# A change to a kernel

A Trainium2 kernel in raw Bass for eight cores. Each change is traced through the code before it is run; then its result is given, and at the end why.

## The inputs

From the reference program:

~~~python
D_MODEL = 1024
BATCH = 4
SEQ = 4096
DEPTH = 1
DEC_BATCH = 16
DEC_SEQ = 32
CHUNK = 64
GLA_HEADS = 4
GLA_DK = 128
GLA_DV = 256
GLA_KEY = GLA_HEADS * GLA_DK
GLA_VAL = GLA_HEADS * GLA_DV
GLA_RANK = 16
GLA_TAU = 16.0
CONV_DIM = D_MODEL
CONV_W = 3
D_FF = -(-8 * D_MODEL // (3 * 256)) * 256
N_MOD = 6
EPS = 1e-6
IN_SIZES = (GLA_KEY, GLA_KEY, GLA_VAL, GLA_VAL, GLA_RANK, CONV_DIM, CONV_DIM, CONV_DIM, D_MODEL, D_MODEL)
IN_DIM = sum(IN_SIZES)
def setup_inputs(seed: int = 0) -> dict:
    key = jax.random.key(seed)
    ks = jax.random.split(key, 24)
    f32 = jnp.float32
    D = D_MODEL
    def nrm(k, shape, scale):
        return jax.random.normal(k, shape, f32) * scale
    return {
        'x_prompt': nrm(ks[0], (BATCH, SEQ, D), 1.0),
        'x_sample': nrm(ks[1], (DEC_BATCH, DEC_SEQ, D), 1.0),
        'c_prompt': nrm(ks[2], (BATCH, D), 1.0),
        'c_sample': nrm(ks[3], (DEC_BATCH, D), 1.0),
        'state_gla': nrm(ks[4], (DEPTH, DEC_BATCH, GLA_HEADS, GLA_DK, GLA_DV), 0.5),
        'cache_conv': nrm(ks[5], (DEPTH, DEC_BATCH, CONV_W - 1, CONV_DIM), 1.0),
        'w_mod': nrm(ks[6], (DEPTH, D, N_MOD * D), 0.5 * D ** -0.5),
        'b_mod': nrm(ks[7], (DEPTH, N_MOD * D), 0.02),
        'norm1_g': 1.0 + nrm(ks[8], (DEPTH, D), 0.02),
        'w_in': nrm(ks[9], (DEPTH, D, IN_DIM), D ** -0.5),
        'w_alpha': nrm(ks[10], (DEPTH, GLA_RANK, GLA_KEY), GLA_RANK ** -0.5),
        'b_alpha': nrm(ks[11], (DEPTH, GLA_KEY), 0.02),
        'gla_norm_g': 1.0 + nrm(ks[12], (DEPTH, GLA_DV), 0.02),
        'w_gla_out': nrm(ks[13], (DEPTH, GLA_VAL, D), GLA_VAL ** -0.5),
        'conv_w': nrm(ks[14], (DEPTH, CONV_W, CONV_DIM), CONV_W ** -0.5),
        'conv_b': nrm(ks[15], (DEPTH, CONV_DIM), 0.02),
        'w_conv_out': nrm(ks[16], (DEPTH, CONV_DIM, D), CONV_DIM ** -0.5),
        'w_o': nrm(ks[17], (DEPTH, D, D), D ** -0.5),
        'norm2_g': 1.0 + nrm(ks[18], (DEPTH, D), 0.02),
        'w_ffn_in': nrm(ks[19], (DEPTH, D, 2 * D_FF), D ** -0.5),
        'w_ffn_out': nrm(ks[20], (DEPTH, D_FF, D), D_FF ** -0.5),
        'norm_f_g': 1.0 + nrm(ks[21], (D,), 0.02),
    }
~~~

## The kernel

This version passes the check below. Parts that the changes do not touch are left out, as marked.

~~~python
# ... lines 1 to 3 stand in the diff
import concourse.mybir as mybir
from concourse.bass_utils import run_bass_kernel_spmd
F32 = mybir.dt.float32
BF16 = mybir.dt.bfloat16
AF = mybir.ActivationFunctionType
ALU = mybir.AluOpType
AX = mybir.AxisListType
D = 1024
KT = 8
IN_DIM = 8208
DFF = 2816
NH = 4
EPS = 1e-6
O_Q, O_K, O_V, O_G, O_A, O_CB, O_CC, O_CH, O_GA, O_GB = 0, 512, 1024, 2048, 3072, 3088, 4112, 5136, 6160, 7184
# ... lines 18 to 21 left out
TM = 2112
TX = 2114
GRP = [(0, 512), (512, 384), (896, 384), (1280, 384), (1664, 448)]
NG = 5
GTILES = [[0, 1, 2, 3], [4, 5, 6], [7, 8, 9], [10, 11, 12], [13, 14, 15, 16]]
TGRP = [g for g in range(NG) for _ in GTILES[g]]
NPB = 4
FM_PARTS = [("q", 4), ("k", 4), ("cb", 8), ("cc", 8), ("ch", 8), ("ga", 8), ("gb", 8), ("go", 8), ("co", 8), ("f1", 44), ("md", 32)]
FM_OFF = {}
_o = 0
for _n, _c in FM_PARTS:
    FM_OFF[_n] = _o
    _o += _c
N_FM = _o
class Reg:
    __slots__ = ("name", "lw", "rd", "ov")
    def __init__(self, name):
        self.name = name
        self.lw = None
        self.rd = []
        self.ov = []
def overlap(a, b):
    a.ov.append(b)
    b.ov.append(a)
class Op:
    __slots__ = ("eng", "fn", "deps", "signal", "count", "dma", "dsem", "dval", "idx", "tag", "pos")
# ... lines 48 to 53 left out
        self.dma = dma
        self.dsem = None
        self.dval = 0
class Prog:
# ... lines 58 to 64 left out
    def op(self, eng, fn, reads=(), writes=(), dma=False, pe_acc=False):
# ... lines 66 to 116 left out
    def emit(self, nc, es, final_wait_eng="sp"):
        sems = {e: es.enter_context(nc.semaphore("s_" + e)) for e in self.ENGS}
        dsems = {e: [es.enter_context(nc.semaphore("d_%s%d" % (e, i))) for i in range(self.NDMA[e])]
# ... lines 120 to 164 left out
def build():
# ... lines 166 to 172 left out
    xp = din("xp", (NPB * 512, D))
# ... lines 174 to 178 left out
    wfm_d = din("wfm", (N_FM, 128, KT * 128))
    wa_d = din("wa", (128, KT * 16))
    w_mod = din("w_mod", (D, 6 * D))
    w_in = din("w_in", (D, IN_DIM))
    w_alpha = din("w_alpha", (16, 512))
# ... lines 184 to 195 left out
    cp_o = dout("cp", (2, D))
    ss_o = dout("ss", (2, NH, 128, 256))
    cs_o = dout("cs", (4, D))
    es = ExitStack()
    with es:
        def sb(name, shape, dt=F32):
            return es.enter_context(nc.sbuf_tensor("sb_" + name, list(shape), dt))
        NW = 13
        wring = sb("wring", (128, NW, 1024), BF16)
        wregs = [Reg("w%d" % i) for i in range(NW)]
        held = set()
        wctr = [0]
        A0 = 0
        C0 = KT * TX * 2
        B0 = 17 * 4096
        D0 = B0 + KT * TM * 2
# ... lines 212 to 215 left out
        def view(off, nbytes, dt=BF16):
            v = arena[:, off // 2:(off + nbytes) // 2]
            return v if dt == BF16 else v.bitcast(F32)
        def mreg(name, ranges, grp_):
            r = Reg(name)
            regions.append((r, ranges, grp_))
            return r
# ... lines 223 to 226 left out
        hT = view(A0, KT * TX * 2).rearrange("p (k t) -> p k t", k=KT)
        r_hT = fm_regs("hT", A0, KT, TX, GRP, "hT")
        r_hTh = mreg("hTh", [(A0 + (k * TX + TM) * 2, A0 + (k * TX + TX) * 2) for k in range(KT)], "hT")
# ... lines 230 to 246 left out
        actT = view(D0, 11 * TM * 2).rearrange("p (k t) -> p k t", k=11)
        r_act = fm_regs("act", D0, 11, TM, GRP, "act")
        def ring(name, off, nbytes, n, grp_, dt=BF16):
            vs, rs = [], []
            for i in range(n):
                vs.append(view(off + i * nbytes, nbytes, dt))
# ... lines 253 to 272 stand in the diff
            kdP.append(view(o_, 4096).rearrange("p (h t) -> p h t", h=NH))
            r_kdP.append([mreg("kdP%d_%d" % (i, h), [(o_ + h * 1024, o_ + (h + 1) * 1024)], "pre") for h in range(NH)])
        bcP, r_bcP = [], []
        for i in range(2):
# ... lines 277 to 283 stand in the diff
        bcM, r_bcM = ring("bcM", D0, TM * 4, 2, "gate", F32)
        aT = view(D0 + 40960, TM * 2)
        r_aT = [mreg("aT%d" % i, [(D0 + 40960 + c0 * 2, D0 + 40960 + (c0 + n) * 2)], "gate") for i, (c0, n) in enumerate([(i * 512, 512) for i in range(4)] + [(TP, 64)])]
        gsg, r_gsg = ring("gsg", D0, 2048, 17, "gsg")
        gB1 = view(D0 + 34816, 8192, F32).rearrange("p (a d) -> p a d", a=2)
        r_gB1 = [mreg("gB1_%d" % i, [(D0 + 34816 + i * 4096, D0 + 34816 + (i + 1) * 4096)], "gB1") for i in range(2)]
# ... lines 290 to 297 stand in the diff
        vtm, r_vtm = ring("vtm", U0 + 4096, 2048, 2, "gla")
        ojunk = view(U0 + 14336, 2048)
        r_ojunk = [mreg("ojunk%d" % h, [(U0 + 14336 + h * 512, U0 + 14336 + (h + 1) * 512)], "gla") for h in range(NH)]
        grow = view(U0, 8192, F32).rearrange("p (a d) -> p a d", a=2)
        r_grow = [mreg("grow%d" % i, [(U0 + i * 4096, U0 + (i + 1) * 4096)], "grow") for i in range(2)]
        ubr, r_ubr = ring("ubr", U0 + 8192, 2056, 2, "conv", F32)
        NU4 = 2 + GRP[4][1] - 64 + 34 * 2
# ... lines 305 to 310 stand in the diff
        r_gB2 = [mreg("gB2_%d" % i, [(U0 + 8192 + i * 4096, U0 + 8192 + (i + 1) * 4096)], "late") for i in range(2)]
        for ia in range(len(regions)):
            ra, rga, ga_ = regions[ia]
            for ib in range(ia + 1, len(regions)):
                rb, rgb, gb_ = regions[ib]
                if ga_ != gb_ and any(l1 < h2 and l2 < h1 for (l1, h1) in rga for (l2, h2) in rgb):
                    overlap(ra, rb)
        wa = sb("wa", (128, KT, 16), BF16); r_wa = Reg("wa")
        walpha = sb("walpha", (16, 512), BF16); r_walpha = Reg("walpha")
# ... lines 320 to 327 left out
        cTf = sb("cTf", (128, KT, 3)); r_cTf = Reg("cTf")
        cTb = sb("cTb", (128, KT, 3), BF16); r_cTb = Reg("cTb")
        modT = sb("modT", (128, 4, KT, 3)); r_modT = [Reg("modT%d" % i) for i in range(4)]
        consts = sb("consts", (128, 4)); r_consts = Reg("consts")
        onesb = sb("onesb", (128, 1), BF16); r_onesb = Reg("onesb")
        nbal = sb("nbal", (128, 4)); r_nbal = Reg("nbal")
# ... lines 334 to 340 stand in the diff
        rstdo = sb("rstdo", (128, 2, 4)); r_rstdo = [Reg("rstdo%d" % i) for i in range(2)]
        prevS = sb("prevS", (128, KT, 4)); r_prevS = Reg("prevS")
        ulastS = sb("ulastS", (128, KT, 4)); r_ulastS = Reg("ulastS")
        ulastP = sb("ulastP", (128, KT, 2)); r_ulastP = Reg("ulastP")
        aTp = sb("aTp", (16, 2, 512), BF16); r_aTp = [Reg("aTp%d" % i) for i in range(2)]
        NT4 = 4
        tmpB = sb("tmpB", (128, NT4, 512)); r_tmpB = [Reg("tmpB%d" % i) for i in range(NT4)]
        psum = es.enter_context(nc.psum_tensor("psum", [128, 8, 512], F32))
        r_ps = [Reg("ps%d" % i) for i in range(8)]
        ps_ctr = [0]
        def newbank():
            i = ps_ctr[0] % 8
            ps_ctr[0] += 1
            return i
# ... lines 355 to 360 left out
        def psf(b):
            return psum[:, b, :]
        def psf2(b):
            return psum[:, b:b + 2, :].rearrange("p a b -> p (a b)")
        def psb(b):
            return psum[:, b, :].bitcast(BF16)
        sel = sb("sel", (3, 2, 128)); r_sel = Reg("sel")
        ctr = {}
        def rot(name, n):
            i = ctr.get(name, 0) % n
            ctr[name] = ctr.get(name, 0) + 1
            return i
        def dma(eng, out, in_, reads, writes):
            return P.op(eng, lambda e: e.dma_start(out=out, in_=in_), reads=reads, writes=writes, dma=True)
        def act(out, in_, func, reads, writes, bias=None, scale=None, accum_out=None):
            kw = {}
            if bias is not None:
                kw["bias"] = bias
            if scale is not None:
                kw["scale"] = scale
            if accum_out is not None:
                kw["accum_out"] = accum_out
            return P.op("act", lambda e: e.activation(out=out, in_=in_, func=func, **kw), reads=reads, writes=writes)
        def tt(out, in0, in1, op, reads, writes, eng="dve"):
            return P.op(eng, lambda e: e.tensor_tensor(out=out, in0=in0, in1=in1, op=op), reads=reads, writes=writes)
        def ts(out, in0, s1, s2, op0, op1, reads, writes, eng="dve"):
            if s2 is None:
                return P.op(eng, lambda e: e.tensor_scalar(out=out, in0=in0, scalar1=s1, scalar2=None, op0=op0), reads=reads, writes=writes)
            return P.op(eng, lambda e: e.tensor_scalar(out=out, in0=in0, scalar1=s1, scalar2=s2, op0=op0, op1=op1), reads=reads, writes=writes)
        def stt(out, in0, scalar, in1, op0, op1, reads, writes, eng="dve"):
            return P.op(eng, lambda e: e.scalar_tensor_tensor(out=out, in0=in0, scalar=scalar, in1=in1, op0=op0, op1=op1), reads=reads, writes=writes)
        def cp(out, in_, reads, writes, eng="dve"):
            return P.op(eng, lambda e: e.tensor_copy(out=out, in_=in_), reads=reads, writes=writes)
        def mm(out, lhsT, rhs, start, stop, reads, writes):
            return P.op("pe", lambda e: e.matmul(out, lhsT=lhsT, rhs=rhs, start=start, stop=stop), reads=reads, writes=writes)
        def tr(out, in_, ident, reads, writes):
            return P.op("pe", lambda e: e.transpose(out=out, in_=in_, identity=ident), reads=reads, writes=writes)
        class W:
# ... lines 399 to 401 left out
            def lhs(self, k):
                return wring[:, self.s, k * 128:(k + 1) * 128]
            def row(self, c0, n):
                return wring[:, self.s, c0:c0 + n]
        def wslot():
            while True:
                s = wctr[0] % NW
# ... lines 409 to 417 stand in the diff
            dma("pool", wring[:, s, :], src, reads=[], writes=[wregs[s]])
            return W(s)
        def run(g):
            for _ in g:
                pass
        def interleave(*gens):
# ... lines 424 to 430 left out
        def merge(gens):
            lists = [g for g in gens if g is not None]
            while lists:
                for g in list(lists):
                    try:
                        next(g)
                    except StopIteration:
                        lists.remove(g)
        def spread(gens):
            todo = [[g, n, 0] for g, n in gens]
            while todo:
                e = min(todo, key=lambda x: (x[2] + 0.5) / x[1])
                try:
                    next(e[0])
                    e[2] += 1
                except StopIteration:
                    todo.remove(e)
        def chain(*gens):
            for g in gens:
                yield from g
# ... lines 451 to 460 left out
        cp(cTb[:], cTf[:], [r_cTf], [r_cTb])
        ts(nbal[:], vecs[:, V_BAL:V_BAL + 4], -1.0, None, ALU.mult, None, [r_vecs], [r_nbal])
        cp(identb[:], identf[:], [r_identf], [r_identb])
        def setup_late():
            dma("sp", rmask[:], rmask_d[:, :], [], [r_rmask])
            dma("sp", maskT[:], maskT_d[:, :], [], [r_maskT])
# ... lines 467 to 474 stand in the diff
                    u = wfm("md", pi * 8 + kk)
                    b = bank()
                    for k in range(KT):
# ... lines 478 to 483 stand in the diff
                    for s_ in range(3):
                        stt(modT[:, mi, :, s_], modT[:, mi, :, s_], 1.0, vecs[:, voff:voff + 8], ALU.add, ALU.mult,
                            [r_modT[mi], r_vecs], [r_modT[mi]])
        def mod_tm_gen():
            cp(sel[0:3, 0, :], identf[0:3, 0:1].broadcast_to([3, 128]), [r_identf], [r_sel])
            cp(sel[0:3, 1, 0:32], identf[0:3, 1:2].broadcast_to([3, 32]), [r_identf], [r_sel])
            cp(sel[0:3, 1, 32:64], identf[0:3, 2:3].broadcast_to([3, 32]), [r_identf], [r_sel])
            for six, gB, r_gB, bo in ((2, gB1, r_gB1, 0), (5, gB2, r_gB2, D)):
# ... lines 492 to 497 left out
                for hf in range(2):
                    tt(grow[0:3, 0, hf * 512:(hf + 1) * 512], psf(6 + hf)[0:3, :], grow[0:3, 1, hf * 512:(hf + 1) * 512], ALU.add, [r_ps[6 + hf], r_grow[1]], [r_grow[0]])
                yield
                for ty in range(2):
                    R = 128 if ty == 0 else 64
                    for hf in range(2):
                        b = 6 + hf
# ... lines 505 to 510 stand in the diff
            n = len(tiles)
# ... lines 512 to 519 stand in the diff
            yield
            for j, (xi, xo, R) in enumerate(srcs):
                act(xnP[xo][0:R, :], xin[xi][0:R, :], AF.Square, [r_xin[xi]], [r_xnP[xo], r_ssq[gi]], accum_out=ssq[0:R, gi * 4 + j:gi * 4 + j + 1])
                yield
            act(rstd[:, c0:c1], ssq[:, c0:c1], AF.Ln, [r_ssq[gi], r_consts], [r_rstd[gi]], scale=1.0 / D, bias=consts[:, 0:1])
            act(rstd[:, c0:c1], rstd[:, c0:c1], AF.Exp, [r_rstd[gi]], [r_rstd[gi]], scale=-0.5)
            yield
            for j, (xi, xo, R) in enumerate(srcs):
                ts(xnP[xo][0:R, :], xin[xi][0:R, :], rstd[0:R, c0 + j:c0 + j + 1], None, ALU.mult, None, [r_xin[xi], r_rstd[gi]], [r_xnP[xo]])
                if j % 2 == 1:
                    yield
        def norm_b(i, dst, dregs, col0):
# ... lines 532 to 534 left out
            for kp in range(4):
# ... lines 536 to 543 left out
                for kk in range(2):
                    k = kp * 2 + kk
                    runs = [(0, np_, 0)]
                    if ns:
                        runs += [(np_, 32, 1), (np_ + 32, 32, 2)]
                    for (c, n, seq) in runs:
# ... lines 550 to 556 stand in the diff
                yield
        def norm_t(i):
            if i < NPB:
                return norm_b(i, hTp[i % 3], r_hTp[i % 3], 0)
            g = i - NPB
# ... lines 562 to 568 stand in the diff
            st = pb % 2
            b = newbank()
            for k in range(KT):
                mm(psf(b)[0:16, :], wa[:, k, :], hTp[pb % 3][:, k, :], k == 0, k == KT - 1, [r_wa, r_hTp[pb % 3][k]], [r_ps[b]])
            cp(aTp[:, st, :], psf(b)[0:16, :], [r_ps[b]], [r_aTp[st]])
            yield
            for h in range(NH):
                ti = rot("tmpB", NT4)
                b = newbank()
                mm(psf(b), walpha[:, h * 128:(h + 1) * 128], aTp[:, st, :], True, True, [r_walpha, r_aTp[st]], [r_ps[b]])
                act(tmpB[:, ti, :], psf(b), AF.Exp, [r_ps[b], r_nbal], [r_tmpB[ti]], scale=-1.0, bias=nbal[:, h:h + 1])
                act(tmpB[:, ti, :], tmpB[:, ti, :], AF.Ln, [r_tmpB[ti], r_consts], [r_tmpB[ti]], bias=consts[:, 1:2])
                P.op("dve", lambda e, h=h, ti=ti: e.tensor_tensor_scan(out=bcP[st][:, h, :], data0=consts[:, 1:2].broadcast_to([128, 512]), data1=tmpB[:, ti, :],
# ... lines 582 to 589 stand in the diff
            for h in range(NH):
                b = newbank()
                for k in range(KT):
                    mm(psf(b), wk[h].lhs(k), hTp[pb % 3][:, k, :], k == 0, k == KT - 1, [wk[h].reg, r_hTp[pb % 3][k]], [r_ps[b]])
                ti = rot("tmpB", NT4)
# ... lines 595 to 636 stand in the diff
                    tr(psb(b)[:, k * 128:(k + 1) * 128], Gbf[h][:, k * 128:(k + 1) * 128], identb[:, :], [r_Gbf[h], r_identb], [r_ps[b]])
                tt(GT[:, :, h * 128:(h + 1) * 128], psb(b).rearrange("p (k d) -> p k d", k=KT), modT[:, 1, :, 0:1].broadcast_to([128, KT, 128]), ALU.mult,
                   [r_ps[b], r_modT[1]], [r_GT])
                yield
            b = newbank()
            ti = rot("tmpB", NT4)
# ... lines 643 to 658 left out
        def gate_a():
            for gi_, (c0, n) in enumerate(GRP):
                b = newbank()
                for k in range(KT):
                    mm(psf(b)[0:16, 0:n], wa[:, k, :], hT[:, k, c0:c0 + n], k == 0, k == KT - 1, [r_wa, r_hT[k][gi_]], [r_ps[b]])
                rg = [r_aT[i] for i, (a0, an) in enumerate(GG) if a0 < c0 + n and c0 < a0 + an]
                cp(aT[0:16, c0:c0 + n], psf(b)[0:16, 0:n], [r_ps[b]], rg)
                yield
        def gate_h(h):
            bi = h % 2
            for i, (c0, n) in enumerate(GG):
                ti = rot("tmpB", NT4)
                b = newbank()
                mm(psf(b)[:, 0:n], walpha[:, h * 128:(h + 1) * 128], aT[0:16, c0:c0 + n], True, True, [r_walpha, r_aT[i]], [r_ps[b]])
                act(tmpB[:, ti, 0:n], psf(b)[:, 0:n], AF.Exp, [r_ps[b], r_nbal], [r_tmpB[ti]], scale=-1.0, bias=nbal[:, h:h + 1])
                act(tmpB[:, ti, 0:n], tmpB[:, ti, 0:n], AF.Ln, [r_tmpB[ti], r_consts], [r_tmpB[ti]], bias=consts[:, 1:2])
                m0 = 0 if n == 512 else 512
                P.op("dve", lambda e, c0=c0, n=n, m0=m0, ti=ti: e.tensor_tensor_scan(out=bcM[bi][:, c0:c0 + n], data0=rmask[:, m0:m0 + n], data1=tmpB[:, ti, 0:n],
                                                                                     initial=0.0, op0=ALU.mult, op1=ALU.add),
                     reads=[r_rmask, r_tmpB[ti]], writes=[r_bcM[bi]])
                yield
            act(eb[:, h, 0:16], bcM[bi][:, 127:TP:128], AF.Exp, [r_bcM[bi]], [r_eb[h]], scale=-1.0 / 16)
            act(eb[:, h, 16:18], bcM[bi][:, TP + 31:TM:32], AF.Exp, [r_bcM[bi]], [r_eb[h]], scale=-1.0 / 16)
        def qk_h(h, wq, wk):
            bi = h % 2
            for w_, OUT, r_OUT, is_q in ((wq, qdT, r_qd, True), (wk, kdT, r_kd, False)):
                for gi_, (c0, n) in enumerate(GRP):
# ... lines 686 to 688 left out
                    ti = rot("tmpB", NT4)
# ... lines 690 to 697 left out
        def g_gen(wg):
            for t in range(17):
                c0, R = tile_cols(t)
                g_ = TGRP[t]
                for hf in range(2):
# ... lines 703 to 705 left out
                    ti = rot("tmpB", NT4)
# ... lines 707 to 711 left out
        def mbank():
            return [2, 3, 6, 7][rot("mbank", 4)]
        def gla_V(t, wv, hf):
            c0, R = tile_cols(t)
            g_ = TGRP[t]
            if hf == 0:
                gst[t]["vi"] = rot("vtm", 2)
            vi = gst[t]["vi"]
# ... lines 720 to 729 stand in the diff
            gst[t] = {"si": si}
            bA, bB = 4, 5
            for h in range(NH):
                mm(psf(bA)[0:R, h * R:(h + 1) * R], kdT[:, h, c0:c0 + R], qdT[:, h, c0:c0 + R], True, True, [r_kd[h][t], r_qd[h][t]], [r_ps[bA]])
            for h in range(NH):
                tr(psb(bB)[0:R, h * 128:(h + 1) * 128], kdT[:, h, c0:c0 + R], identb[:, :], [r_kd[h][t], r_identb], [r_ps[bB]])
            mk, r_mk = (maskT, r_maskT) if R == 128 else (maskS, r_maskS)
# ... lines 737 to 749 stand in the diff
            gst[t]["ob"] = [0, 1]
            for h in range(NH):
                bo = gst[t]["ob"][h // 2]
                ob = psf(bo)[:, (h % 2) * 256:(h % 2 + 1) * 256]
                mm(ob[0:R, :], sTm[si][0:R, h * R:(h + 1) * R], vtm[vi][0:R, h * 256:(h + 1) * 256], True, False, [r_sTm[si], r_vtm[vi]], [r_ps[bo]])
                if t < NPT:
                    mm(ob[0:R, :], qdT[:, h, c0:c0 + R], Sbf[:, h, :], False, True, [r_qd[h][t], r_Sbf[h]], [r_ps[bo]])
                else:
                    for s in range(2):
                        mm(ob[32 * s:32 * s + 32, :], qdT[:, h, c0 + 32 * s:c0 + 32 * s + 32], Sbfs[:, s, h, :], False, True,
                           [r_qd[h][t], r_Sbfs[s]], [r_ps[bo]])
        def gla_U(t):
            for h in range(NH):
                pv = psf(4 + h // 2)[:, (h % 2) * 256:(h % 2 + 1) * 256]
                if t == 0:
# ... lines 765 to 775 stand in the diff
            so = rot("so", 2)
            gst[t]["so"] = so
            for h in range(NH):
                if t < NPT - 1:
                    act(Sbf[:, h, :], S32[:, h, :], AF.Copy, [r_S32[h], r_eb[h]], [r_Sbf[h]], scale=eb[:, h, t:t + 1])
# ... lines 781 to 803 left out
        def gla_gen(wv):
# ... lines 805 to 808 left out
            for step in range(n + 3):
# ... lines 810 to 815 left out
                if a is not None:
                    gla_V(a, wv, 0)
                    yield
                    gla_V(a, wv, 1)
                    yield
                if b is not None:
# ... lines 822 to 829 stand in the diff
                        gla_U(b)
                    if d is not None:
                        gla_C(d)
                    yield
                    yield from gla_N(b)
# ... lines 835 to 839 left out
        def conv_gen(bank):
            n4 = GRP[4][1] - 64
            Us = ub4[:, 2 + n4:NU4].rearrange("p (s t) -> p s t", s=2)
            for c in range(KT):
# ... lines 844 to 897 left out
                for g in range(4):
                    cu(g)
                    cx, r_cx = taps(g)
                    yield
                    cv(g, cx, r_cx)
                    if g == 3:
                        cx, r_cx = taps(4)
# ... lines 905 to 919 stand in the diff
                for g, (c0, n) in enumerate(GRP):
                    prev = None
                    for i in range(2):
                        wg_, wy = ws[2 * i], ws[2 * i + 1]
                        bg = bank()
                        for k in range(KT):
                            mm(psf(bg)[:, 0:n], wg_.lhs(k), hT[:, k, c0:c0 + n], k == 0, k == KT - 1, [wg_.reg, r_hT[k][g]], [r_ps[bg]])
                        ti = rot("tmpB", NT4)
# ... lines 928 to 944 left out
        def wo_gen(wo, filler):
            xv = [xnb_[0], xnb_[1]] + [tmpB[:, i, :].bitcast(BF16) for i in range(2)]
            xg = [r_xnb[0], r_xnb[1], r_tmpB[0], r_tmpB[1]]
            st = {}
# ... lines 949 to 960 left out
            def stats(t):
# ... lines 962 to 964 left out
                xi = rot("xnb4", 4)
# ... lines 966 to 969 left out
            def scale(t):
                R = tile_cols(t)[1]
                xi, gi = st[t]
                ts(xv[xi][0:R, :], xres[0:R, t, :], rstd[0:R, gi * 4:gi * 4 + 1], None, ALU.mult, None, r_xres[t] + [r_rstd[gi]], [xg[xi]])
            def post(t):
                c0, R = tile_cols(t)
                g_ = TGRP[t]
                xi, gi = st[t]
                for (k0, nk, on_act) in ((0, 4, True), (4, 2, True), (6, 2, False)):
# ... lines 979 to 982 left out
                    for kk in range(nk):
                        k = k0 + kk
                        for (co, nn, seq) in ([(0, 128, 0)] if R == 128 else [(0, 32, 1), (32, 32, 2)]):
                            o_ = h2T[:, k, c0 + co:c0 + co + nn]
# ... lines 987 to 1004 left out
        def ffn1_gen(part):
            for j in range(11):
                jj = part * 11 + j
                w1, w2 = wfm("f1", jj), wfm("f1", 22 + jj)
                for g, (c0, n) in enumerate(GRP):
# ... lines 1010 to 1012 left out
                    ti = rot("tmpB", NT4)
# ... lines 1014 to 1019 left out
        def ffn2_gen(part):
# ... lines 1021 to 1026 left out
            st = {}
# ... lines 1028 to 1032 left out
            for t in range(17):
# ... lines 1034 to 1046 left out
                if part == 1:
                    gi = rot("ssq", 4)
                    sc = gi * 4
                    st[t] = gi
                    xi = rot("xnb", 2)
                    act(xnb_[xi][0:R, :], xres[0:R, t, :], AF.Square, r_xres[t], [r_xnb[xi], r_ssq[gi]], accum_out=ssq[0:R, sc:sc + 1])
                    act(rstd[0:R, sc:sc + 1], ssq[0:R, sc:sc + 1], AF.Ln, [r_ssq[gi], r_consts], [r_rstd[gi]], scale=1.0 / D, bias=consts[0:R, 0:1])
                    act(rstd[0:R, sc:sc + 1], rstd[0:R, sc:sc + 1], AF.Exp, [r_rstd[gi]], [r_rstd[gi]], scale=-0.5)
                yield
# ... lines 1056 to 1097 stand in the diff
            else:
                interleave(qk_h(h, wq[h], wk[h]), pre_final_a())
            if h + 2 < NH:
                wq.append(wfm("q", h + 2))
# ... lines 1102 to 1128 stand in the diff
        wo = [wrow(w_o[k * 128:(k + 1) * 128, :]) for k in range(KT)]
        f1 = ffn1_gen(0)
        run(wo_gen(wo, f1))
        run(f1)
        run(ffn2_gen(0))
        run(ffn1_gen(1))
# ... lines 1135 to 1142 left out
def prepare_inputs(ncores, x_prompt, x_sample, c_prompt, c_sample, state_gla, cache_conv, w_mod, b_mod, norm1_g,
# ... lines 1144 to 1170 left out
    parts = []
# ... lines 1172 to 1183 left out
    wfm = np.ascontiguousarray(np.concatenate(parts, axis=0))
    wa = np.ascontiguousarray(wi[:, O_A:O_A + 16].reshape(KT, 128, 16).transpose(1, 0, 2).reshape(128, KT * 16))
# ... lines 1186 to 1188 left out
    for c in range(ncores):
        sq, hf = c // 2, c % 2
# ... lines 1191 to 1202 left out
def assemble(ncores, res):
# ... lines 1204 to 1212 left out
    for c in range(ncores):
        r = res[c]
        sq, hf = c // 2, c % 2
# ... lines 1216 to 1232 left out
~~~

## The check

Each version is built for the chip and then run in the instruction-level simulator with its race detector on. The run must end, and the outputs must be finite and agree with the reference within bounds. A version can fail by a data race, a semaphore race, a deadlock, NaN or inf, wrong values, a read of memory that it has not written, or a refusal by the build. The simulator fills memory that was never written with NaN and refuses most reads of bytes that still belong to an earlier tile.

## Change 1, to the kernel above

~~~diff
--- before.py
+++ after.py
@@ -1,3 +1,4 @@
+import itertools
 import numpy as np
 from contextlib import ExitStack
 import concourse.bass as bass
@@ -253,20 +254,17 @@
                 rs.append(mreg("%s%d" % (name, i), [(off + i * nbytes, off + (i + 1) * nbytes)], grp_))
             return vs, rs
         xnP, r_xnP = ring("xnP", B0, 2048, 16, "pre")
-        for o_, n_ in ((C0, 3), (C0 + 30720, 1)):
+        for o_, n_ in ((C0, 3), (C0 + 30720, 2), (D0 + 16384, 2), (D0 + 37888, 4)):
             xa, xb = ring("xnQ%d" % o_, o_, 2048, n_, "pre")
             xnP, r_xnP = xnP + xa, r_xnP + xb
-        NXN = 20
         hTp, r_hTp = [], []
-        for i in range(3):
-            o_ = D0 + 21504 + i * 8192
-            hTp.append(view(o_, 8192).rearrange("p (k t) -> p k t", k=KT))
-            r_hTp.append([mreg("hTp%d_%d" % (i, k), [(o_ + k * 1024, o_ + (k + 1) * 1024)], "pre") for k in range(KT)])
+        for c_ in (1536, 512, 1024):
+            hTp.append(hT[:, :, c_:c_ + 512])
+            r_hTp.append([mreg("hTp%d_%d" % (c_, k), [(A0 + (k * TX + c_) * 2, A0 + (k * TX + c_ + 512) * 2)], "pre") for k in range(KT)])
         S32 = view(D0 + 34816, 4096, F32).rearrange("p (h v) -> p h v", h=NH)
         r_S32 = [mreg("S32_%d" % h, [(D0 + 34816 + h * 1024, D0 + 34816 + (h + 1) * 1024)], "gla") for h in range(NH)]
         Sbf = view(D0 + 38912, 2048).rearrange("p (h v) -> p h v", h=NH)
         r_Sbf = [mreg("Sbf_%d" % h, [(D0 + 38912 + h * 512, D0 + 38912 + (h + 1) * 512)], "gla") for h in range(NH)]
-        G32, r_G32 = ring("G32", C0 + 6144, 4096, NH, "pre", F32)
         kdP, r_kdP = [], []
         for i in range(2):
             o_ = C0 + 22528 + i * 4096
@@ -277,7 +275,7 @@
             o_ = D0 + i * 8192
             bcP.append(view(o_, 8192, F32).rearrange("p (h t) -> p h t", h=NH))
             r_bcP.append([mreg("bcP%d_%d" % (i, h), [(o_ + h * 2048, o_ + (h + 1) * 2048)], "pre") for h in range(NH)])
-        kdtmP, r_kdtmP = ring("kdtmP", D0 + 16384, 1024, 5, "pre")
+        kdtmP, r_kdtmP = ring("kdtmP", C0 + 6144, 1024, 16, "pre")
         GT = view(C0 + 6144, 8192).rearrange("p (k d) -> p k d", k=KT)
         r_GT = mreg("GT", [(C0 + 6144, C0 + 6144 + 8192)], "fin")
         Gbf, r_Gbf = ring("Gbf", C0 + 22528, 2048, NH, "fin")
@@ -290,8 +288,6 @@
         Sbfs = view(C0 + 17408, 4096).rearrange("p (s h v) -> p s h v", s=2, h=NH)
         r_Sbfs = [mreg("Sbfs%d" % s, [(C0 + 17408 + s * 2048, C0 + 17408 + (s + 1) * 2048)], "gla") for s in range(2)]
         s0s, r_s0s = ring("s0s", C0 + 21504, 4096, 2, "gla", F32)
-        Xs = view(C0 + 29696, 4096, F32)
-        r_X = mreg("X", [(C0 + 29696, C0 + 33792)], "gla")
         sTm, r_sTm = ring("sTm", D0 + 40960, 1024, 2, "gla")
         kdtm, r_kdtm = ring("kdtm", D0 + 43008, 1024, 2, "gla")
         ogb, r_ogb = ring("ogb", U0, 2048, 2, "gla")
@@ -305,6 +301,13 @@
         ub4 = view(U0 + 12304, NU4 * 4, F32)
         r_ub4 = mreg("ub4", [(U0 + 12304, U0 + 12304 + NU4 * 4)], "conv")
         xin, r_xin = ring("xin", U0, 4096, 4, "xin", F32)
+        xin2, r_xin2 = ring("xinB", D0 + 21504, 4096, 4, "xin", F32)
+        xin, r_xin = xin + xin2, r_xin + r_xin2
+        for s_ in (9, 11, 0):
+            xin.append(wring[:, s_:s_ + 2, :].rearrange("p a b -> p (a b)").bitcast(F32))
+            r_xin.append(Reg("xinW%d" % s_))
+            overlap(r_xin[-1], wregs[s_])
+            overlap(r_xin[-1], wregs[s_ + 1])
         xnb_, r_xnb = ring("xnb", U0, 2048, 2, "late")
         tmpA, r_tmpA = ring("tmpA", U0 + 4096, 2048, 2, "late", F32)
         gB2 = view(U0 + 8192, 8192, F32).rearrange("p (a d) -> p a d", a=2)
@@ -334,7 +337,6 @@
         ssq = sb("ssq", (128, 16)); r_ssq = [Reg("ssq%d" % i) for i in range(4)]
         rstd = sb("rstd", (128, 16)); r_rstd = [Reg("rstd%d" % i) for i in range(4)]
         nbP = sb("nbP", (128, 2, 4)); r_nbP = [Reg("nbP%d" % i) for i in range(2)]
-        deP = sb("deP", (128, 2, 4)); r_deP = [Reg("deP%d" % i) for i in range(2)]
         ksum = sb("ksum", (128, 4)); r_ksum = Reg("ksum")
         eb = sb("eb", (128, NH, 18)); r_eb = [Reg("eb%d" % h) for h in range(NH)]
         ssqo = sb("ssqo", (128, 2, 4)); r_ssqo = [Reg("ssqo%d" % i) for i in range(2)]
@@ -409,9 +411,9 @@
                 wctr[0] += 1
                 if s not in held:
                     return s
-        def wfm(part, i):
+        def wfm(part, i, after=()):
             s = wslot()
-            dma("pool", wring[:, s, :], wfm_d[FM_OFF[part] + i], reads=[], writes=[wregs[s]])
+            dma("pool", wring[:, s, :], wfm_d[FM_OFF[part] + i], reads=after, writes=[wregs[s]])
             return W(s)
         def wrow(src):
             s = wslot()
@@ -467,8 +469,7 @@
             dma("sp", maskS[:], maskS_d[:, :], [], [r_maskS])
             dma("sp", flag[:], flag_d[:, :], [], [r_flag])
             dma("sp", gn[:], gn_d[:, :], [], [r_gn])
-            dma("pool", wa[:], wa_d.rearrange("p (k c) -> p k c", c=16), [], [r_wa])
-            dma("pool", walpha[:], w_alpha[:, :], [], [r_walpha])
+        mdregs = []
         def mod_fm_gen(parts, bank=newbank):
             for (pi, six, mi) in parts:
                 for kk in range(8):
@@ -478,6 +479,7 @@
                         mm(psf(b)[:, 0:3], u.lhs(k), cTb[:, k, :], k == 0, k == KT - 1, [u.reg, r_cTb], [r_ps[b]])
                     col = V_BMOD + six * 8 + kk
                     ts(modT[:, mi, kk, :], psf(b)[:, 0:3], vecs[:, col:col + 1], None, ALU.add, None, [r_ps[b], r_vecs], [r_modT[mi]])
+                    mdregs.append(u.reg)
                     yield
                 if mi in (1, 3):
                     voff = V_N1 if mi == 1 else V_N2
@@ -505,6 +507,7 @@
                         mm(psf(b)[0:R, :], sel[0:3, ty, 0:R], grow[0:3, 0, hf * 512:(hf + 1) * 512], True, True, [r_sel, r_grow[0]], [r_ps[b]])
                         act(gB[0:R, ty, hf * 512:(hf + 1) * 512], psf(b)[0:R, :], AF.Copy, [r_ps[b]], [r_gB[ty]])
                     yield
+        xlast = [0]
         def norm_a(i, after=[]):
             tiles = blk_tiles(i)
             gi = rot("ssq", 4)
@@ -512,8 +515,9 @@
             c0, c1 = gi * 4, gi * 4 + n
             srcs = []
             for j, (src, R) in enumerate(tiles):
-                xi = rot("xin", 4)
-                xo = rot("xnP", NXN)
+                xi = 8 + j if i == NPB + NG - 2 else rot("xin", 8)
+                xlast[0] = xi
+                xo = rot("xnP", 16) if i < NPB else 16 + rot("xnM", 11)
                 dma("sp", xin[xi][0:R, :], src, after, [r_xin[xi]])
                 srcs.append((xi, xo, R))
             xts[i] = [(xo, R) for (_, xo, R) in srcs]
@@ -550,7 +554,7 @@
                         o_ = dst[:, k, col0 + c:col0 + c + n]
                         i_ = psb(b)[:, kk * 512 + c:kk * 512 + c + n]
                         rr = [r_ps[b], r_modT[1], r_modT[0]]
-                        if kp % 2 == 0:
+                        if kp == 0 or (kp == 2 and i % 2):
                             act(o_, i_, AF.Identity, rr, [dregs[k]], scale=modT[:, 1, k, seq:seq + 1], bias=modT[:, 0, k, seq:seq + 1])
                         else:
                             ts(o_, i_, modT[:, 1, k, seq:seq + 1], modT[:, 0, k, seq:seq + 1], ALU.mult, ALU.add, rr, [dregs[k]])
@@ -562,7 +566,7 @@
             return norm_b(i, hT, [r_hT[k][g] for k in range(KT)], GRP[g][0])
         def blk_tiles(i):
             if i < NPB:
-                return [(xp[(i * 4 + j) * 128:(i * 4 + j + 1) * 128, :], 128) for j in range(4)]
+                return [(xp[((NPB - 1 - i) * 4 + j) * 128:((NPB - 1 - i) * 4 + j + 1) * 128, :], 128) for j in range(4)]
             return [(xm[t * 128:(t + 1) * 128, :], 128) if t < NPT else (xs[:, :], 64) for t in GTILES[i - NPB]]
         xts = {}
         def pre_gate(pb):
@@ -582,8 +586,10 @@
                                                                         initial=0.0, op0=ALU.mult, op1=ALU.add),
                      reads=[r_consts, r_tmpB[ti]], writes=[r_bcP[st][h]])
                 yield
-            ts(nbP[:, st, :], bcP[st][:, :, 511], -1.0 / 16, None, ALU.mult, None, r_bcP[st], [r_nbP[st]])
-            act(deP[:, st, :], nbP[:, st, :], AF.Exp, [r_nbP[st]], [r_deP[st]])
+            if pb == 0:
+                ts(nbP[:, st, :], bcP[st][:, :, 511], -1.0 / 16, None, ALU.mult, None, r_bcP[st], [r_nbP[st]])
+            else:
+                stt(nbP[:, st, :], bcP[st][:, :, 511], -1.0 / 16, nbP[:, 1 - st, :], ALU.mult, ALU.add, r_bcP[st] + [r_nbP[1 - st]], [r_nbP[st]])
             yield
         def pre_keys(pb, wk):
             st = pb % 2
@@ -595,42 +601,35 @@
                 act(tmpB[:, ti, :], bcP[st][:, h, :], AF.Exp, [r_bcP[st][h], r_nbP[st]], [r_tmpB[ti]], scale=1.0 / 16, bias=nbP[:, st, h:h + 1])
                 tt(kdP[st][:, h, :], psf(b), tmpB[:, ti, :], ALU.mult, [r_ps[b], r_tmpB[ti]], [r_kdP[st][h]])
                 yield
-        def pre_state(pb):
+        def pre_ktm(pb):
             st = pb % 2
-            kts = []
             for t in range(4):
-                ki = rot("kdtmP", 5)
-                kts.append(ki)
+                ki = pb * 4 + t
                 b = newbank()
                 for h in range(NH):
                     tr(psb(b)[:, h * 128:(h + 1) * 128], kdP[st][:, h, t * 128:(t + 1) * 128], identb[:, :], [r_kdP[st][h], r_identb], [r_ps[b]])
-                act(kdtmP[ki], psb(b)[:, 0:512], AF.Copy, [r_ps[b]], [r_kdtmP[ki]])
-                if t % 2 == 1:
-                    yield
-            bk = newbank()
-            for h in range(NH):
-                for t in range(4):
-                    mm(psf(bk)[:, h:h + 1], kdtmP[kts[t]][:, h * 128:(h + 1) * 128], onesb[:, :], t == 0, t == 3, [r_kdtmP[kts[t]], r_onesb], [r_ps[bk]])
-            if pb == 0:
-                cp(ksum[:], psf(bk)[:, 0:4], [r_ps[bk]], [r_ksum])
-            else:
-                tt(ksum[:], ksum[:], deP[:, st, :], ALU.mult, [r_ksum, r_deP[st]], [r_ksum])
-                tt(ksum[:], psf(bk)[:, 0:4], ksum[:], ALU.add, [r_ps[bk], r_ksum], [r_ksum])
+                cp(kdtmP[ki], psb(b)[:, 0:512], [r_ps[b]], [r_kdtmP[ki]])
+                yield
+        def pre_state():
+            NT = NPB * 4
+            xs_ = [xts[j // 4][j % 4][0] for j in range(NT)]
             for h in range(NH):
                 b = newpair()
                 for hf in range(2):
-                    for t in range(4):
-                        xo = xts[pb][t][0]
-                        mm(psf(b + hf), kdtmP[kts[t]][:, h * 128:(h + 1) * 128], xnP[xo][:, hf * 512:(hf + 1) * 512], t == 0, t == 3,
-                           [r_kdtmP[kts[t]], r_xnP[xo]], [r_ps[b + hf]])
-                if pb == 0:
-                    cp(G32[h], psf2(b), [r_ps[b], r_ps[b + 1]], [r_G32[h]])
-                else:
-                    stt(G32[h], G32[h], deP[:, st, h:h + 1], psf2(b), ALU.mult, ALU.add, [r_G32[h], r_deP[st], r_ps[b], r_ps[b + 1]], [r_G32[h]])
-                yield
+                    for j in range(NT):
+                        mm(psf(b + hf), kdtmP[j][:, h * 128:(h + 1) * 128], xnP[xs_[j]][:, hf * 512:(hf + 1) * 512], j == 0, j == NT - 1,
+                           [r_kdtmP[j], r_xnP[xs_[j]]], [r_ps[b + hf]])
+                        if j % 8 == 7:
+                            yield
+                    (act(Gbf[h][:, hf * 512:(hf + 1) * 512], psf(b + hf), AF.Copy, [r_ps[b + hf]], [r_Gbf[h]]) if hf else
+                     cp(Gbf[h][:, hf * 512:(hf + 1) * 512], psf(b + hf), [r_ps[b + hf]], [r_Gbf[h]]))
+            b = newbank()
+            for h in range(NH):
+                for j in range(NT):
+                    mm(psf(b)[:, h:h + 1], kdtmP[j][:, h * 128:(h + 1) * 128], onesb[:, :], j == 0, j == NT - 1, [r_kdtmP[j], r_onesb], [r_ps[b]])
+            cp(ksum[:], psf(b)[:, 0:4], [r_ps[b]], [r_ksum])
+            yield
         def pre_final_a():
-            for h in range(NH):
-                act(Gbf[h], G32[h], AF.Copy, [r_G32[h]], [r_Gbf[h]])
             for h in range(NH):
                 b = newbank()
                 for k in range(KT):
@@ -720,10 +719,7 @@
             b = mbank()
             for k in range(KT):
                 mm(psf(b)[0:R, :], hT[:, k, c0:c0 + R], wv[k].row(hf * 512, 512), k == 0, k == KT - 1, [r_hT[k][g_], wv[k].reg], [r_ps[b]])
-            if hf == 0:
-                act(vtm[vi][0:R, 0:512], psf(b)[0:R, :], AF.Copy, [r_ps[b]], [r_vtm[vi]])
-            else:
-                cp(vtm[vi][0:R, 512:1024], psf(b)[0:R, :], [r_ps[b]], [r_vtm[vi]])
+            act(vtm[vi][0:R, hf * 512:(hf + 1) * 512], psf(b)[0:R, :], AF.Copy, [r_ps[b]], [r_vtm[vi]])
         def gla_A(t):
             c0, R = tile_cols(t)
             si = rot("sm", 2)
@@ -737,13 +733,13 @@
             tt(sTm[si][0:R, 0:NH * R].rearrange("p (h i) -> p h i", h=NH), psf(bA)[0:R, 0:NH * R].rearrange("p (h i) -> p h i", h=NH),
                mk[0:R, 0:R].unsqueeze(1).broadcast_to([R, NH, R]), ALU.mult, [r_ps[bA], r_mk], [r_sTm[si]])
             act(kdtm[si][0:R, :], psb(bB)[0:R, 0:512], AF.Copy, [r_ps[bB]], [r_kdtm[si]])
-        def gla_S(t, s):
+        def gla_S(t, s, bks=(4, 5)):
             R = tile_cols(t)[1]
             vi, si = gst[t]["vi"], gst[t]["si"]
             p0, p1 = (0, R) if s is None else (32 * s, 32 * s + 32)
             for h in range(NH):
-                mm(psf(4 + h // 2)[:, (h % 2) * 256:(h % 2 + 1) * 256], kdtm[si][p0:p1, h * 128:(h + 1) * 128], vtm[vi][p0:p1, h * 256:(h + 1) * 256], True, True,
-                   [r_kdtm[si], r_vtm[vi]], [r_ps[4 + h // 2]])
+                mm(psf(bks[h // 2])[:, (h % 2) * 256:(h % 2 + 1) * 256], kdtm[si][p0:p1, h * 128:(h + 1) * 128], vtm[vi][p0:p1, h * 256:(h + 1) * 256], True, True,
+                   [r_kdtm[si], r_vtm[vi]], [r_ps[bks[h // 2]]])
         def gla_O(t):
             c0, R = tile_cols(t)
             vi, si = gst[t]["vi"], gst[t]["si"]
@@ -765,11 +761,10 @@
                     tt(S32[:, h, :], S32[:, h, :], pv, ALU.add, [r_S32[h], r_ps[4 + h // 2]], [r_S32[h]])
                 else:
                     stt(S32[:, h, :], S32[:, h, :], eb[:, h, t - 1:t], pv, ALU.mult, ALU.add, [r_S32[h], r_eb[h], r_ps[4 + h // 2]], [r_S32[h]])
-        def gla_X(s):
-            X3 = Xs.rearrange("p (h v) -> p h v", h=NH)
-            tt(Xs, psum[:, 4:6, :].rearrange("p a b -> p (a b)"), s0s[s], ALU.add, [r_ps[4], r_ps[5], r_s0s[s]], [r_X])
-            for h in range(NH):
-                act(s0s[s][:, h * 256:(h + 1) * 256], X3[:, h, :], AF.Copy, [r_X, r_eb[h]], [r_s0s[s]], scale=eb[:, h, 16 + s:17 + s])
+        def gla_X(s, bks):
+            for h in range(NH):
+                stt(s0s[s][:, h * 256:(h + 1) * 256], psf(bks[h // 2])[:, (h % 2) * 256:(h % 2 + 1) * 256], eb[:, h, 16 + s:17 + s], s0s[s][:, h * 256:(h + 1) * 256],
+                    ALU.mult, ALU.add, [r_ps[bks[h // 2]], r_eb[h], r_s0s[s]], [r_s0s[s]])
             dma("sp", ss_o[s].rearrange("h p v -> p h v"), s0s[s].rearrange("p (h v) -> p h v", h=NH), [r_s0s[s]], [])
         def gla_N(t):
             R = tile_cols(t)[1]
@@ -822,8 +817,9 @@
                     if b == NPT:
                         gla_O(b)
                         for s in range(2):
-                            gla_S(b, s)
-                            gla_X(s)
+                            bks = (4, 5) if s == 0 else (mbank(), mbank())
+                            gla_S(b, s, bks)
+                            gla_X(s, bks)
                     else:
                         gla_S(b, None)
                         gla_O(b)
@@ -905,15 +901,16 @@
                     yield
                 cv(4, cx, r_cx)
                 yield
-        def cache_out(src, nrow, regs_src, dst):
+        def cache_out(src, nrow, regs_src, dst, bank):
             for half in range(2):
-                b = newbank()
+                b = bank()
                 for cc_ in range(4):
                     c = half * 4 + cc_
                     tr(psf(b)[0:nrow, cc_ * 128:(cc_ + 1) * 128], src[:, c, :], identf[:, :], [regs_src, r_identf], [r_ps[b]])
                 ti = rot("tmpB", NT4)
                 cp(tmpB[0:nrow, ti, :], psf(b)[0:nrow, :], [r_ps[b]], [r_tmpB[ti]])
                 dma("sp", dst[:, half * 512:(half + 1) * 512], tmpB[0:nrow, ti, :], [r_tmpB[ti]], [])
+                yield
         def y_gen(bank):
             for c in range(KT):
                 ws = [wfm("ga", c), wfm("go", c), wfm("gb", c), wfm("co", c)]
@@ -1056,42 +1053,55 @@
             if part == 1:
                 final(16)
         run(norm_a(0))
-        setup_late()
+        dma("pool", wa[:], wa_d.rearrange("p (k c) -> p k c", c=16), [], [r_wa])
+        dma("pool", walpha[:], w_alpha[:, :], [], [r_walpha])
         run(mod_fm_gen([(0, 0, 0), (1, 1, 1)]))
         wk = []
         for h in range(NH):
             u = wfm("k", h)
             held.add(u.s)
             wk.append(u)
-        na1 = norm_a(1, [r_modT[0]])
-        next(na1)
+        NBK = NPB + NG
+        nas = [None] * NBK
+        def begin(i):
+            if i < NBK and nas[i] is None:
+                nas[i] = norm_a(i, ldafter[0])
+                next(nas[i])
+                ldafter[0] = [r_xin[xlast[0]]]
+        ldafter = [[mdregs[11]]]
+        begin(1)
+        begin(2)
         run(norm_t(0))
-        spread([(na1, 8), (pre_gate(0), 6)])
-        NBK = NPB + NG
-        for s_ in range(-1, NBK - 1):
+        cp(hT[:, :, TM:TX], hTp[0][:, :, 510:512], r_hTp[0], [r_hTh])
+        spread([(pre_gate(0), 6), (nas[1], 7)])
+        state = pre_state()
+        spread([(norm_t(1), 4), (pre_keys(0, wk), 4), (nas[2], 7)])
+        for s_ in range(0, NBK - 2):
             parts = []
+            begin(s_ + 3)
+            begin(s_ + 4)
+            parts.append((norm_t(s_ + 2), 4))
             if s_ + 3 < NBK:
-                parts.append((norm_a(s_ + 3), 8))
-            if s_ + 2 < NBK:
-                parts.append((norm_t(s_ + 2), 4))
-            if 0 <= s_ < NPB:
+                parts.append((nas[s_ + 3], 7))
+            if 0 < s_ < NPB:
                 parts.append((pre_keys(s_, wk), 4))
-            if 0 < s_ + 1 < NPB:
+            if s_ + 1 < NPB:
                 parts.append((pre_gate(s_ + 1), 6))
             if 0 <= s_ - 1 < NPB:
-                parts.append((pre_state(s_ - 1), 6))
+                parts.append((pre_ktm(s_ - 1), 4))
+            if s_ >= NPB + 1:
+                parts.append((itertools.islice(state, 5), 5))
             spread(parts)
-            if s_ == NPB - 1:
-                cp(hT[:, :, TM:TX], hTp[(NPB - 1) % 3][:, :, 510:512], r_hTp[(NPB - 1) % 3], [r_hTh])
+        setup_late()
         b = newbank()
-        ti = rot("xin", 4)
+        ti = rot("xin", 8)
         dma("sp", xin[ti][0:4, :], cc0_d[:, :], [], [r_xin[ti]])
         for c in range(KT):
             tr(psf(b)[:, c * 4:(c + 1) * 4], xin[ti][0:4, c * 128:(c + 1) * 128], identf[0:4, 0:4], [r_xin[ti], r_identf], [r_ps[b]])
         cp(prevS[:], psf(b)[:, 0:KT * 4].rearrange("p (c f) -> p c f", f=4), [r_ps[b]], [r_prevS])
-        run(gate_a())
-        run(gate_h(0))
-        wq = [wfm("q", h) for h in range(2)]
+        spread([(gate_a(), 5), (itertools.islice(state, 3), 3)])
+        spread([(gate_h(0), 5), (state, 4)])
+        wq = [wfm("q", h, [r_hT[0][1]]) for h in range(2)]
         for h in range(NH):
             if h + 1 < NH:
                 interleave(qk_h(h, wq[h], wk[h]), gate_h(h + 1))
@@ -1102,27 +1112,32 @@
         held.clear()
         for s in range(2):
             dma("sp", s0s[s].rearrange("p (h v) -> p h v", h=NH), s0_d[s].rearrange("h p v -> p h v"), [], [r_s0s[s]])
+        for s in range(2):
+            cp(Sbfs[:, s, :, :], s0s[s].rearrange("p (h v) -> p h v", h=NH), [r_s0s[s]], [r_Sbfs[s]])
+            for h in range(NH):
+                act(s0s[s][:, h * 256:(h + 1) * 256], s0s[s][:, h * 256:(h + 1) * 256], AF.Copy, [r_s0s[s], r_eb[h]], [r_s0s[s]], scale=eb[:, h, 16 + s:17 + s])
         wg = [wrow(w_in[k * 128:(k + 1) * 128, O_G:O_G + D]) for k in range(KT)]
         run(g_gen(wg))
+        conv = conv_gen(mbank)
+        next(conv)
         wv = []
         for k in range(KT):
             u = wrow(w_in[k * 128:(k + 1) * 128, O_V:O_V + D])
             held.add(u.s)
             wv.append(u)
+        next(conv)
+        next(conv)
+        next(conv)
+        next(conv)
         run(pre_final_b(wv))
-        for s in range(2):
-            cp(Sbfs[:, s, :, :], s0s[s].rearrange("p (h v) -> p h v", h=NH), [r_s0s[s]], [r_Sbfs[s]])
-        conv = conv_gen(mbank)
         gla = gla_gen(wv)
-        spread([(gla, 114), (conv, 80)])
+        spread([(gla, 114), (conv, 75)])
         held.clear()
         for h in range(NH):
             dma("sp", sp_o[h, :, :], S32[:, h, :], [r_S32[h]], [])
-        cache_out(ulastS, 4, r_ulastS, cs_o)
-        cache_out(ulastP, 2, r_ulastP, cp_o)
         def ybank():
             return rot("ybank", 6)
-        merge([y_gen(ybank), chain(mod_tm_gen(), mod_fm_gen([(2, 3, 2), (3, 4, 3)], ybank))])
+        spread([(y_gen(ybank), 80), (chain(mod_tm_gen(), cache_out(ulastS, 4, r_ulastS, cs_o, ybank), cache_out(ulastP, 2, r_ulastP, cp_o, ybank), mod_fm_gen([(2, 3, 2), (3, 4, 3)], ybank)), 46)])
         for t in range(17):
             R = 128 if t < NPT else 64
             dma("sp", xres[0:R, t, :], x_src(t), [], r_xres[t])
~~~

### Trace

1. Hunks in order.
 - `itertools` import.
 - `xnP` grows to 16+3+2+2+4 = 27 slots. `hTp` moves into columns of `hT`. `G32` is removed.
 - `kdtmP` becomes 16 slots at C0+6144. `Xs` is removed.
 - `xin` gains four slots at D0+21504 and three over `wring` slots (9,10), (11,12), (0,1).
 - `deP` is removed. `wfm` takes `after`. The `wa`/`walpha` loads move. `mdregs` collects weight regions.
 - `norm_a` gets new slot rules, `norm_b` a new engine choice, and `blk_tiles` reverses the prefix blocks.
 - `nbP` becomes cumulative. `pre_state` splits into `pre_ktm` and one long generator whose PSUM pair stays open over yields.
 - `gla_V` copies on ACT. `gla_S`/`gla_X` take banks, and `s0s` is prescaled.
 - `cache_out` becomes a generator. The driver is reordered, with `conv` started early.

2. Layout. C0 = 33824, B0 = 69632, D0 = 103424.
 - C0 side: `xnP` 0..6144, `kdtmP` 6144..22528, `kdP` 22528..30720, `xnP` 30720..34816, below B0−C0 = 35808.
 - D0 side: `bcP` 0..16384, `xnP` 16384..20480, `xin` 21504..37888, `xnP` 37888..46080, below actT's 46464.
 - Regions that share group "pre" are therefore disjoint, as they must be, since `overlap` is called only across groups.

3. `hTp` inside `hT`. Could a main block overwrite a prefix block still in use?
 - Blocks 0..3 use columns 1536, 512, 1024, 1536.
 - `norm_t(3)` at s_=1 rewrites 1536 after `pre_gate(0)` and `pre_keys(0)`, both emitted before the loop.
 - Main block 4 (s_=2) writes 0..511, which no prefix block uses. Block 5 (s_=3) writes 512..895 after `pre_keys(1)` at s_=1. Block 6 (s_=4) writes 896..1279 after `pre_keys(2)`. Blocks 7 and 8 write 1280..2111 after `pre_keys(3)` at s_=3.
 - Groups "pre" and "hT" differ, so the overlaps carry dependencies. Closed.

4. Halo. `cp(hT[:, :, TM:TX], hTp[0][:, :, 510:512]...)` follows `norm_t(0)`. With `(NPB - 1 - i)`, block 0 holds rows 1536..2047, so columns 510:512 are the last two prefix tokens. It is emitted before `norm_t(3)` rewrites that slot. Correct.

5. Decay in reverse. Block 0 gets nbP = −bc[511]/16. A later-processed (earlier-in-time) block adds its own −bc[511]/16 to `nbP[:, 1 - st, :]`. Its key factor exp(bc/16 + nbP) is the decay to the end of the whole prefix, so a plain sum replaces the `deP` rescaling. `kdtmP[pb*4+t]` pairs with `xts[j // 4][j % 4]`, the same tile. `pre_gate(s_+1)` writes the other `nbP` and `bcP` parity from `pre_keys(s_)`. The `stt` has an immediate scalar and SBUF inputs, which is legal.

6. Input slots. Does `begin` reuse a slot whose readers are not yet emitted?
 - Blocks take 0-3, 4-7, 0-3, 4-7, 0-3, {4,5,6}, {7,0,1}, the wring slots {8,9,10}, {2,3,4,5}.
 - s_=0: `begin(3)` and `begin(4)` follow the finished `nas[1]` and `nas[2]`. s_=1: `begin(5)` follows `nas[3]`, run at s_=0. s_=2: `begin(6)` follows `nas[3]` and `nas[4]`. s_=4: `begin(8)` follows `nas[4]` and `nas[5]`.
 - No `after` region is among the slots its own block writes. Each waits on an earlier load, so no cycle.
 - `ssq` has four slots; block i+4 starts when block i is finished.
 - Main `xnP`: block 7 gets 26,16,17 and block 8 gets 18..21. The old users were read by `norm_t(4)` (s_=2) and `norm_t(5)` (s_=3), while the new writes come at s_=4 and 5. Closed.

7. `xin` over weights. From the printed calls, sixteen "md" loads take slots 0..12,0,1,2 and the k weights 3..6, held. Slots 9..12,0,1 miss them; the first two `wq` loads take 7 and 8. The `overlap` calls order the rest. The merged view is contiguous, 2048 bf16 to 1024 fp32.

8. The long `state` generator holds a PSUM pair while others call `newbank()`, which cycles over 8 banks. Can a wrap hit an open accumulation? After the pair, six calls are safe.
 - It yields 4 times per head plus one, 17 in all: 5 + 5 + 3 + 4. `islice` does not consume beyond its count.
 - h0: S1..S5 at s_=5, against four `norm_t(7)` calls, taking one bank per kp (that line is left out; two 512-column halves fill one). At most 4.
 - h1: allocated at the end of S5, drained at S9 (key .7) after norm keys .125, .375, .625: 3 calls.
 - h2: allocated at S9, hf=1 drained at S13. Calls: one norm (.875), one for `prevS`, then `gate_a` at .1, .3, .5, .7 before S13 at .833 (the .5 tie takes the gate first): 4. Total 6, exactly b+2..b+7.
 - h3: allocated at S13, drained at S17 (.875). Calls: `gate_a` at .9, then `gate_h(0)` at .1, .3, .5, .7: 5.
 No wrap. Each bank opens with `j == 0` and no other group shares it, so `first_mm` cannot clear a foreign partial sum.

9. Operand lifetimes for `state`. `xnP` 0..15 and `kdtmP` 0..15 are untouched until S17. `gate_h(0)` writes `bcM` at D0..16896, over `bcP` and a consumed `xnP` slot. `Gbf` first lands at S3 over `kdP`, whose last reader `pre_ktm(3)` is at s_=4. `GT` overlays `kdtmP` only in `pre_final_a`. The offsets of qdT and kdT are left out; qk_h starts after S17.

10. `setup_late` now runs after the norms. Its `rmask` is first read in `gate_h`, later. `wa` and `walpha` load before `pre_gate(0)`. Closed.

11. `gla_X`. Old: (psum + s0)·eb. New: s0s is scaled by eb, then psum·eb + s0s. Equal. `Sbfs` is copied before the scaling, and `eb` columns 16,17 come from `gate_h`. The `stt` has one PSUM input, within the Trainium skill's PSUM rule of one tensor input for VectorE. For s=1 two successive `mbank()` calls give distinct banks, with no yield before the reads. `Sbfs` at C0+17408 misses `GT` (ends at 14336).

12. Early `conv`: five steps before `pre_final_b` reads `GT`. Does conv overwrite it, or lose weights?
 - The passing budget of 80 gives ten yields per c, and 75 remain, so only c=0 has started. Where conv's output lies is left out.
 - The three weights per c follow the eight `wg` slots, and eight `wv` loads fill other slots of 13. A deeper prefetch would not fit the five slots left free in the old order.
 - The printed loop has two yields per g and one at the end; one more lies in the hidden part. If it stands first, step five ends after `cv(1)`, with no `cx` pending.

13. `cache_out` beside `y_gen`: one `ybank` and one `tmpB` slot per step, written and sent within the step. With `spread` given 46 for the chain to 80, a `tmpB` held over one y yield sees about one extra rotation of four. `mod_tm_gen` keeps banks 6 and 7; `ybank` stays below 6.

14. Weighing. The riskiest new access is the h2 pair, closed by the exact count of six `newbank` calls in step 8. What remains are the unseen conv output address and pre_final_b's body. No printed line shows a fault, so the forecast is a pass.

Verdict before the run: it passes the check (chance of passing: 85 in 100).

### Result

The version passed the check. It also gave the right result on a Trainium2 chip.

## Why change 1 passed

A near version failed with a data race:

~~~text
PsumBankConflict: PSUM bank conflict (core 0): DVE READ(psum) and the earlier Activation READ(psum) both use PSUM bank 0, partitions 0-31, and nothing orders them: the earlier instruction is Activation instruction #7 and engine DVE is only synchronized with Activation instructions through #6.
Prior Instruction I-8898 : ACT Activation out=[dt.bfloat16@sb_arena_set+1536:[[83136, 128], [1, 512]]] in=[dt.bfloat16@psum_set:[[8192, 128], [1, 512]], dt.float32@sb_modT_set:[[96, 128], [1, 1]], dt.float32@sb_modT_set+24:[[96, 128], [1, 1]], 0] func=ActivationFunctionType.Identity  update:S[s_act]++1
[cut]
~~~

From that version to this one:

~~~diff
--- before.py
+++ after.py
@@ -555,5 +555,5 @@
                         i_ = psb(b)[:, kk * 512 + c:kk * 512 + c + n]
                         rr = [r_ps[b], r_modT[1], r_modT[0]]
-                        if k in (0, 2, 5):
+                        if kp == 0 or (kp == 2 and i % 2):
                             act(o_, i_, AF.Identity, rr, [dregs[k]], scale=modT[:, 1, k, seq:seq + 1], bias=modT[:, 0, k, seq:seq + 1])
                         else:
@@ -720,8 +720,5 @@
             for k in range(KT):
                 mm(psf(b)[0:R, :], hT[:, k, c0:c0 + R], wv[k].row(hf * 512, 512), k == 0, k == KT - 1, [r_hT[k][g_], wv[k].reg], [r_ps[b]])
-            if hf == 0:
-                act(vtm[vi][0:R, 0:512], psf(b)[0:R, :], AF.Copy, [r_ps[b]], [r_vtm[vi]])
-            else:
-                act(vtm[vi][0:R, 512:1024], psf(b)[0:R, :], AF.Copy, [r_ps[b]], [r_vtm[vi]])
+            act(vtm[vi][0:R, hf * 512:(hf + 1) * 512], psf(b)[0:R, :], AF.Copy, [r_ps[b]], [r_vtm[vi]])
         def gla_A(t):
             c0, R = tile_cols(t)
@@ -1141,5 +1138,5 @@
         def ybank():
             return rot("ybank", 6)
-        merge([y_gen(ybank), chain(mod_tm_gen(), cache_out(ulastS, 4, r_ulastS, cs_o, ybank), cache_out(ulastP, 2, r_ulastP, cp_o, ybank), mod_fm_gen([(2, 3, 2), (3, 4, 3)], ybank))])
+        spread([(y_gen(ybank), 80), (chain(mod_tm_gen(), cache_out(ulastS, 4, r_ulastS, cs_o, ybank), cache_out(ulastP, 2, r_ulastP, cp_o, ybank), mod_fm_gen([(2, 3, 2), (3, 4, 3)], ybank)), 46)])
         for t in range(17):
             R = 128 if t < NPT else 64
~~~

The change rebalances the copies in `norm_b` between ACT and DVE, and that is where it could most easily have broken. Both `kk` values of one `kp` read the same bank through `i_ = psb(b)[:, kk * 512 + c:...]`, and they carry `r_ps[b]` only as a read, so nothing printed orders two readers on different engines. The line `if kp == 0 or (kp == 2 and i % 2):` depends on `kp` and `i`, never on `kk`. Every reader of one bank therefore sits on one engine.

The near version had `if k in (0, 2, 5):`, which put k=0 on ACT and k=1 on DVE over the same bank. Its message names an ACT Identity read of bank 0 with output at arena +1536, which fits block 0, k=0 in the moved `hTp`. The DVE read is not identified but is likely the `ts` for k=1.

The deciding rule is in the message: two engines on one bank and the same partitions, unordered, conflict, even read against read. The Trainium skill's PSUM page says the same of the chip (`PSUM_COLLISION`). The unchanged kernel's `kp % 2 == 0` kept this split too.

The trace in hindsight. The forecast was right, but the trace never tested the risk that the near version exposes: step 1 lists "a new engine choice" and no later step returns to it. Step 8's count settles a different risk, the open pair, and recounts correctly (4, 3, 6 and 5 calls).

Step 9 is false in "`gate_h(0)` writes `bcM` at D0..16896, over `bcP` and a consumed `xnP` slot": h=0 writes only `bcM[0]`, 8448 bytes from D0, which overlays `bcP` alone.

Step 12 rested on left-out conv lines and step 13 on a guess about rotation. The result settles those doubts, as the run raised no fault there.

To carry over. When a change splits PSUM reads between ACT and DVE, list which reads share one bank and check that they stay on one engine or are ordered, because two unordered reads conflict too.
